# A change to a kernel

A Trainium2 kernel in raw Bass. Each change is traced through the code before it is run; then its result is given, and at the end why.

## The inputs

From the reference program:

~~~python
D_MODEL = 1024
BATCH = 1
SEQ = 2048
DEPTH = 1
GDN_HEAD_DIM = 128
GDN_WIDTH = D_MODEL // 2
GDN_HEADS = GDN_WIDTH // GDN_HEAD_DIM
GDN_CONV = 4
CHUNK = 64
SC_WIDTH = D_MODEL - GDN_WIDTH
SC_GROUPS = 8
SC_CONV = 3
MIX_WIDTH = GDN_WIDTH + SC_WIDTH
IN_COLS = 4 * GDN_WIDTH + 2 * GDN_HEADS + 3 * SC_WIDTH
N_MEM = 256
XATTN_HEADS = 4
XATTN_HEAD_DIM = D_MODEL // XATTN_HEADS
D_FF = ((8 * D_MODEL + 3 * 256 - 1) // (3 * 256)) * 256
EPS = 1e-6
kernel_name = "hybrid_gdn_shortconv_memxattn_block"
_drawn_inputs = setup_inputs
def setup_inputs(seed: int = 0) -> dict:
    key = jax.random.key(seed)
    ks = jax.random.split(key, 24)
    f32 = jnp.float32
    L = DEPTH
    def dense(k, fan_in, shape):
        return jax.random.normal(k, shape, f32) * (fan_in ** -0.5)
    def gain(k, n):
        return 1.0 + 0.02 * jax.random.normal(k, (L, n), f32)
    dt = jnp.exp(jax.random.uniform(ks[5], (L, GDN_HEADS), f32, np.log(1e-3), np.log(1e-1)))
    return {
        "x": jax.random.normal(ks[0], (BATCH, SEQ, D_MODEL), f32),
        "mem": jax.random.normal(ks[1], (BATCH, N_MEM, D_MODEL), f32),
        "norm_mix_g": gain(ks[2], D_MODEL),
        "w_in": dense(ks[3], D_MODEL, (L, D_MODEL, IN_COLS)),
        "conv_qkv_w": dense(ks[4], GDN_CONV, (L, GDN_CONV, 3 * GDN_WIDTH)),
        "a_log": jnp.log(jax.random.uniform(ks[6], (L, GDN_HEADS), f32, 1.0, 16.0)),
        "dt_bias": dt + jnp.log(-jnp.expm1(-dt)),
        "gdn_norm_g": gain(ks[7], GDN_HEAD_DIM),
        "conv_sc_w": dense(ks[8], SC_CONV, (L, SC_CONV, SC_WIDTH)),
        "sc_norm_g": gain(ks[9], SC_WIDTH),
        "w_out": dense(ks[10], MIX_WIDTH, (L, MIX_WIDTH, D_MODEL)),
        "norm_x_g": gain(ks[11], D_MODEL),
        "norm_mem_g": gain(ks[12], D_MODEL),
        "w_xq": dense(ks[13], D_MODEL, (L, D_MODEL, D_MODEL)),
        "w_xk": dense(ks[14], D_MODEL, (L, D_MODEL, D_MODEL)),
        "w_xv": dense(ks[15], D_MODEL, (L, D_MODEL, D_MODEL)),
        "w_xo": dense(ks[16], D_MODEL, (L, D_MODEL, D_MODEL)),
        "norm_ffn_g": gain(ks[17], D_MODEL),
        "w_gate": dense(ks[18], D_MODEL, (L, D_MODEL, D_FF)),
        "w_up": dense(ks[19], D_MODEL, (L, D_MODEL, D_FF)),
        "w_down": dense(ks[20], D_FF, (L, D_FF, D_MODEL)),
        "norm_final_g": 1.0 + 0.02 * jax.random.normal(ks[21], (D_MODEL,), f32),
    }
def setup_inputs(seed=0):
    import zlib
    import numpy as np
    out = dict(_drawn_inputs(seed))
    spreads = {}
    factors = {'gdn_norm_g': 7.845,
     'sc_norm_g': 4.825,
     'norm_x_g': 8.0,
     'norm_mem_g': 8.0,
     'norm_ffn_g': 4.748,
     'norm_final_g': 2.747}
    for name, (base, spread) in spreads.items():
        noise = np.random.default_rng([zlib.crc32(name.encode()), seed]).standard_normal(out[name].shape)
        drawn = base * np.exp(spread * noise) if base else spread * noise
        out[name] = __import__('jax').numpy.asarray(drawn.astype(out[name].dtype))
    for name, factor in factors.items():
        out[name] = (out[name] * factor).astype(out[name].dtype)
    return out
~~~

## The kernel

This version passes the check below. Parts that the changes do not touch are left out, as marked.

~~~python
import concourse.bass as bass
from concourse import mybir
from contextlib import ExitStack
f32 = mybir.dt.float32
f32r = mybir.dt.float32r
ACT = mybir.ActivationFunctionType
ALU = mybir.AluOpType
AX = mybir.AxisListType
P = 128
SEQ = 2048
D = 1024
KT = D // P
HALF = 1024
NHALF = SEQ // HALF
TT = HALF // P
CH = 512
NCH = HALF // CH
NH = 4
HD = 128
# ... lines 20 to 25 stand in the diff
LEVELS = 7
MEM_UNITS = 3 * KT
QKVZ_UNITS = 4 * NH
# ... lines 29 to 41 stand in the diff
    ["p%d" % i for i in range(8, 16)])}
RING = 4
CONSTS = 36
GD = {n: i + 1 for i, n in enumerate(
    "copy a neg min bmin w1 wm eq mx rc l1 l2 l3 sp g b1 b2 gc gl fd nb nn".split())}
# ... lines 47 to 50 left out
ROW_PASSES = KT // 2 + HP + NPAIR
# ... lines 52 to 57 left out
def block_kernel(nc, x, mem, w_units, w_ab, conv_w, sc_w, a_log, dt_bias, gdn_g, sc_g,
                 g_mix, g_mem, g_x, g_ffn, g_fin, out):
    ctx = ExitStack()
    with ctx:
        cursor = [16512]
        def sb(name, shape, dt=f32, at=None):
            size = 4
            for s in shape[1:]:
                size *= s
            size = (size + 31) // 32 * 32
            if at is None:
                at = cursor[0]
                cursor[0] += size
            else:
                at, at_list = at[0], at
                at_list[0] += size
            assert at + size <= 229344, (name, at + size)
            return nc.alloc_sbuf_tensor_at(name, shape, dt, offset=at)
# ... lines 76 to 101 left out
        stat = {k: sb("stat_" + k, [P, 2]) for k in ("ss", "t", "l", "y", "u", "w", "v", "r")}
        act_hi_at = cursor[0]
# ... lines 104 to 112 stand in the diff
        raw_at = cursor[0]
        raw = [sb(f"raw{i}", [P, D]) for i in range(3)]
        overlay = cursor[0]
        prep_raw = raw[0:2] + [sb(f"prep_raw{i}", [P, D], at=[overlay + 24576 + i * 4096])
                               for i in range(2)]
        row_hi = sb("row_hi", [P, 2, HALF], f32r)
        row_lo = sb("row_lo", [P, 2, HALF], f32r)
# ... lines 120 to 123 left out
        xn = sb("xn", [P, 2, D])
        z = [overlay + 32768]
        conv_in = [sb(f"conv_in{i}", [P, 3 + HALF], at=z) for i in range(2)]
        conv_acc = sb("conv_acc", [P, 2, CH], at=z)
# ... lines 128 to 133 stand in the diff
        mix_even_lo = sb("mix_even_lo", [P, 2, HALF], f32r, at=[act_hi_at + 8192])
        junk_last = sb("junk_last", [P, D], at=[act_lo_at])
        result = sb("result", [P, TT, D], at=[act_hi_at])
        mix_first = sb("mix_first", [P, 2, D], at=[act_lo_at])
# ... lines 138 to 174 left out
        z = [temps]
        sg = sb("sg", [P, 2, CH], at=z)
# ... lines 177 to 184 stand in the diff
        def sems(names):
            for n in names.split():
                S[n] = sem(n)
        sems("const_in const_made wab_hi_ready wab_lo_ready gain_in")
# ... lines 189 to 195 stand in the diff
        sems("halo_in conv_step conv_ready halo_out stage_ready st_stored0 st_stored1")
        sems("gct_ready gc_stored ldg ld0 ld1 ldz0 ldz1 sq_ready sqh_ready sql_ready rln_ready rn_ready gu_ready diff_ready egb_ready relu_ready "
# ... lines 198 to 201 left out
        sems("gc_full nrm_full kt_full vt_full gram_full a1t_full y_full xy_full xt_full w_full "
             "vn_full o_full kv_full ont_full")
        sems("sc_full0 sc_full1 scn_full c_out u_ready sc_halo_in sc_halo_out sc_step0 sc_step1 "
             "scy_ready0 scy_ready1 scsq_ready scln_ready scr_ready scyn_ready y_stored")
        sems("row_full0 row_full1 row_out0 row_out1 h_in0 h_in1 h_in2 h_in3 mix_in0 mix_in1 "
             "mix_hi_ready mix_lo_ready")
        sems("s_full mx_step mx_ready p_exp rs_ready p_ready pt_full pt_hi pt_lo")
        sems("gu_full0 gu_full1 sg_ready ga_ready0 ga_ready1 ah_ready al_ready0 al_ready1")
        def bank(b, n=1):
            return PS[:, b:b + n, :] if n > 1 else PS[:, b, :]
        def flat(ap):
            return ap.rearrange("p a b -> p (a b)")
# ... lines 214 to 221 left out
        def even_blocks(t, l):
            return t.rearrange("p h (m e c) -> p (h m) e c", e=2, c=1 << l)[:, :, 0, :]
# ... lines 224 to 242 stand in the diff
            return (row_hi, row_lo)[hl][:, kt - 2, :]
        def tile_no(half, hp, t):
            return (half * HP + hp) * TT + t
        def prep_bank(item):
            kind, i = item[0], int(item[1:])
# ... lines 248 to 250 left out
        def prep_halves(item):
            kind, i = item[0], int(item[1:])
            if kind == "k":
                src = PS[:, i % 2, 0:N_MEM]
                return src, act_hi[:, i, N_MEM:2 * N_MEM], act_lo[:, i, N_MEM:2 * N_MEM]
            b = prep_bank(item)
            if kind == "v":
                cols = slice(2 * N_MEM, 3 * N_MEM)
# ... lines 259 to 269 stand in the diff
        def norm_bank(t):
            return 0 if t == 0 or t % 2 else 2
# ... lines 272 to 292 left out
        def squares_lo(pool, n):
            pool.wait_ge(S["sqh_ready"], n + 1)
            pool.wait_ge(S["nrm_full"], n)
            pool.tensor_tensor(sq_lo[:, :, :, :].rearrange("p a h t -> p (a h t)"),
                               rn[:, :, :, :].rearrange("p a h t -> p (a h t)"),
                               sq_hi[:, :, :, :].rearrange("p a h t -> p (a h t)").bitcast(f32),
                               ALU.subtract).then_inc(S["sql_ready"], 1)
# ... lines 300 to 387 left out
        def load_chunk(act, half, m, par):
            cols = bass.ds(half * HALF + m * P, P)
# ... lines 390 to 496 left out
        def chunk_act(act, half, m, par, j, first, last, split_hi):
            n = half * TT + m
            R = half * 4 + j
            for step in STEPS:
# ... lines 501 to 514 left out
                if step[0] == "y":
# ... lines 516 to 523 left out
                    act.activation(hflat(Tm[:, :, :]), bank(2 if l == 1 else 5)[:, 0:2 * P],
                                   ACT.Copy).then_inc(S["t_ready"], 1)
                if par == 0 and step == "y2":
                    act.wait_ge(S["sc_full0"], R * 3 + 1)
                    act.wait_ge(S["sc_halo_out"], R)
                    act.activation(sc_u[:, 2:2 + CH], bank(0), ACT.Copy).then_inc(S["c_out"], 1)
# ... lines 530 to 564 left out
                if step == "w":
                    act.wait_ge(S["w_full"], n + 1)
                    act.wait_ge(S["vn_full"], n)
                    act.activation(hflat(wt[:, :, :]), bank(7), ACT.Copy).then_inc(S["wt_ready"], 1)
# ... lines 569 to 582 left out
        def end_act(act, half):
# ... lines 584 to 592 left out
            store_sc(act, half, 3, 0)
            store_sc(act, half, 3, 1)
# ... lines 595 to 618 stand in the diff
            act.wait_ge(S["mx_ready"], q + 1)
            act.wait_ge(S["pt_full"], q - 1 if t >= 2 else tile_no(half, hp, 0))
            for e in range(2):
                last = act.activation(pp[:, par, e, :], PS[:, par, e * N_MEM:(e + 1) * N_MEM],
# ... lines 623 to 625 left out
        def att_pt_hi(act, half, hp, t):
            rp = half * ROW_PASSES + R_ATT + hp
            act.wait_ge(S["pt_full"], tile_no(half, hp, t) + 1)
            if t >= 3:
                act.wait_ge(S[f"row_full{(t - 3) % 2}"], rp * 4 + (t - 3) // 2 + 1)
            else:
                for par in range(2):
# ... lines 633 to 650 stand in the diff
                    split_hi(nth_load(half, L_FFN), i - 8, i - 8)
                if 4 <= i < TT + 4:
                    stats(i - 4)
        def ffn_act(act, half, j, split_hi, last):
            R = half * NPAIR + j
            for f in range(2):
                if f == 1:
                    act.wait_ge(S["row_full1"], (half * ROW_PASSES + R_FFN + j) * 4)
                for u in range(2):
                    split_hi(nth_load(half, L_FFN + j * 3 + 1 + f), 2 + 2 * f + u, u)
                for c in range(2):
# ... lines 662 to 666 left out
                    act.wait_ge(S["row_full1"], (half * ROW_PASSES + R_FFN + j) * 4)
# ... lines 668 to 715 left out
            step("sp", lambda: dve.scalar_tensor_tensor(flat(g["t3"]), flat(g["t0"]), 0.0,
                                                        flat(g["t3"]), ALU.max, ALU.add))
# ... lines 718 to 793 left out
        def sc_tap(dve, R, j, c, i):
            w = scw[:, bass.ds(j, 1), i:i + 1].rearrange("p n k -> p (n k)")
            src = sc_u[:, c * CH + i:c * CH + i + CH]
# ... lines 797 to 827 left out
        def chunk_dve(dve, half, m, par, j, first, last):
# ... lines 829 to 833 left out
            for step in STEPS:
# ... lines 835 to 861 left out
                if step[0] == "x":
                    dve.wait_ge(S["xy_full"], n * 6 + l)
                    dve.wait_ge(S["x_ready"], n * LEVELS + l)
                    dve.tensor_tensor(
                        odd_blocks(Xm[:, :, :], l), odd_blocks(Xm[:, :, :], l),
                        bank(4)[:, 0:NH * P // 2].rearrange("p (m c) -> p m c", c=1 << l),
                        ALU.subtract).then_inc(S["x_ready"], 1)
# ... lines 869 to 919 left out
        def end_dve(dve, half):
# ... lines 921 to 923 left out
            sc_normalise(dve, R, 3, 0)
            normalise_o(dve, n)
# ... lines 926 to 937 stand in the diff
            dve.wait_ge(S["s_full"], q + 1)
            if t >= 2:
# ... lines 940 to 954 left out
        def att_pt_lo(dve, half, hp, t):
            dve.wait_ge(S["pt_hi"], tile_no(half, hp, t) + 1)
# ... lines 957 to 1100 left out
                sc_sums(pe, R, 0)
        def att_scores(pe, half, hp, t):
# ... lines 1103 to 1118 stand in the diff
            q = tile_no(half, hp, t)
            pe.wait_ge(S["p_ready"], q + 1)
            pe.wait_ge(S["pt_lo"], q - 1 if t >= 2 else tile_no(half, hp, 0))
            if t == 0 and hp == 0:
                pe.wait_ge(S["row_out1"], (half * ROW_PASSES + R_ATT) * 4)
# ... lines 1124 to 1127 left out
                        pp[:, t % 2, e, s * P:(s + 1) * P], ident[:, :])
            last.then_inc(S["pt_full"], 1)
# ... lines 1130 to 1136 stand in the diff
                ns = slice(nh * CH, (nh + 1) * CH)
                out_ap = PS[:, 4 + 2 * (t % 2) + nh, :]
                for kt in range(4):
                    nc.tensor.matmul(out_ap, pt_hi[:, t % 3, kt, :], vw_part(0, kt)[:, ns],
# ... lines 1141 to 1159 left out
        def _(sp):
            def load_unit(n, source, slot):
                if not isinstance(n, int) or n >= 2:
# ... lines 1163 to 1179 stand in the diff
            for dst, src in ((mem_in[:, :, :], mem.rearrange("(t p) c -> p t c", p=P)), (cw[:, :, :, :], conv_w), (scw[:, :, :], sc_w), (scg[:, :, :], sc_g),
                             (gdng[:, :], gdn_g),
                             (nega[:, :], a_log[0:1, :].broadcast_to([P, NH])),
                             (dtb[:, :], dt_bias[0:1, :].broadcast_to([P, NH]))):
                sp.dma_start(dst, src).then_inc(S["const_in"], 16)
# ... lines 1185 to 1192 stand in the diff
                    if k == 1:
                        sp.wait_ge(S["row_full1"], half * ROW_PASSES * 4)
                        sp.dma_start(gain_mix[:, :], g_mix[0:1, :].broadcast_to([P, D]))\
# ... lines 1196 to 1203 stand in the diff
                    sp.wait_ge(S["pr_full"], PREP[f"t{n - 4 - 2 * KT}"] + 1)
                elif n >= 4:
                    sp.wait_ge(S["w_lo_ready"], n - 3 - KT)
                sp.dma_start(prep_raw[n % 4][:, :], w_units[source, :, :])\
# ... lines 1208 to 1214 stand in the diff
                load_gain(g_x, norm_no(half, 1, 0))
                with sp.Fori(0, 4) as j:
                    for u in range(3):
                        load_unit(unit(half, U_MIX + j * 3 + u), SRC_MIX + j * 3 + u, u)
                for kk in range(KT):
                    load_unit(unit(half, U_OUT + kk), SRC_OUT + kk, kk % 2)
                    if kk == 1:
                        sp.wait_ge(S["oo_ready"], (half + 1) * TT)
                        sp.wait_ge(S["y_stored"], (half + 1) * 16 * 8)
                        sp.wait_ge(S["o_stored"], (half + 1) * 16 * TT)
                        for k in range(2):
                            sp.wait_ge(S[f"mix_in{k}"], (half * KT // 2 + 1) * 16)
                        for k in range(TT // 2):
# ... lines 1228 to 1245 stand in the diff
                    load_unit(unit(half, U_FFN + u), SRC_FFN + u, u % 2)
                with sp.Fori(0, NPAIR - 1) as j:
                    for u in range(6):
                        load_unit(unit(half, U_FFN + 6 + j * 6 + u), SRC_FFN + 6 + j * 6 + u, u % 2)
                load_gain(g_fin, norm_no(half, 3, 0))
            sp.wait_ge(S["out_stored"], NHALF * TT * 16)
        @block.gpsimd
        def _(pool):
# ... lines 1254 to 1264 left out
            pool.memset(raw[2][:, :], 0.0).then_inc(made(), 1)
# ... lines 1266 to 1275 left out
            for lo in (0, 64):
                pool.wait_ge(made(), n)
                pool.memset(group_ones[lo:lo + 64, lo:lo + 64], 1.0).then_inc(made(), 1)
# ... lines 1279 to 1298 left out
            def split_lo(n):
                number, slot, raw_slot = n
                pool.wait_ge(S["w_hi_ready"], number + 1)
# ... lines 1302 to 1307 stand in the diff
                                   w_hi[slot][:, :].bitcast(f32), ALU.subtract)\
                    .then_inc(S["w_lo_ready"], 1)
            pool.tensor_copy(ones_r[:, :], ones[:, :]).then_inc(made(), 1)
            pool.wait_ge(S["wab_hi_ready"], 3)
            pool.tensor_tensor(wab_lo[:, :], raw[2][:, 0:KT * 8 + P], wab_hi[:, :].bitcast(f32),
                               ALU.subtract).then_inc(S["wab_lo_ready"], 1)
# ... lines 1314 to 1319 left out
            with pool.Fori(0, NHALF) as half:
# ... lines 1321 to 1333 left out
                for i in range(KT // 2):
                    for k in range(2):
                        hi = mix_even_hi[:, k, :] if i % 2 == 0 else row_hi[:, k, :]
                        lo = mix_even_lo[:, k, :] if i % 2 == 0 else row_lo[:, k, :]
# ... lines 1338 to 1340 left out
                        pool.tensor_tensor(lo, (mix_first if i == 0 else mixraw)[:, k, :], hi.bitcast(f32), ALU.subtract)\
                            .then_inc(S["mix_lo_ready"], 1)
# ... lines 1343 to 1349 stand in the diff
                        split_lo((unit(half, U_FFN + t - 3), t - 3, t - 3))
                with pool.Fori(0, NPAIR - 1) as j:
# ... lines 1352 to 1354 left out
        @block.scalar
        def _(act):
# ... lines 1357 to 1362 stand in the diff
                    act.wait_ge(S["xn_ready"], no - 1)
                act.activation(squares[:, :], src, ACT.Square, accum_out=stat["ss"][:, par:par + 1])\
# ... lines 1365 to 1368 left out
                act.activation(stat["l"][:, par:par + 1], stat["ss"][:, par:par + 1], ACT.Ln,
                               bias=EPS, scale=1.0 / D).then_inc(S["ln_ready"], 1)
# ... lines 1371 to 1373 left out
            def norm_hi(t, count, b=None):
                b = 4 + 2 * (t % 2) if b is None else b
                act.wait_ge(S[f"tr_full{t % 2}"], count + 1)
                act.activation(act_hi[:, :, t * P:(t + 1) * P],
                               bank(b, 2).rearrange("p b (k t) -> p (b k) t", k=4),
                               ACT.Copy).then_inc(S["tr_hi"], 1)
            def norm_act(half, which, ready):
                def hi(t):
# ... lines 1382 to 1384 left out
                for s in range(TT + 2):
# ... lines 1386 to 1393 left out
                    if s >= 2 and which == 3:
                        t = s - 2
                        act.wait_ge(S["xn_ready"], norm_no(half, 3, t) + 1)
# ... lines 1397 to 1411 left out
            def split_hi_prep(n, slot):
                act.wait_ge(S[PREP_RAW[n % 4]], 16 * (n // 4 + 1))
                act.activation(w_hi[slot][:, :], prep_raw[n % 4][:, :], ACT.Copy)\
                    .then_inc(S["w_hi_ready"], 1)
            for n in range(2 * KT):
                if RING <= n < RING + KT:
                    act.wait_ge(S["pr_full"], n - RING + 1)
                elif n >= RING + KT:
                    act.wait_ge(S["vm_full"], n - RING - KT + 1)
# ... lines 1421 to 1439 left out
            with act.Fori(0, NHALF) as half:
                act.preload_act_table_set("natural_log_exp_and_others")
# ... lines 1442 to 1449 stand in the diff
                        .then_inc(S["ab_out"], 1)
                gates_act(act, half)
                act.preload_act_table_set("silu_and_others")
                with act.Fori(0, NH) as j:
                    R = half * NH + j
                    for u in range(4):
                        split_hi(nth_load(half, L_QKVZ + j * 2 + u // 2 + 1), (u + 2) % 4, u % 2)
                        for c in range(NCH):
                            g = u * 2 + c
                            b = g % 4
                            if u < 3:
# ... lines 1461 to 1464 left out
                                act.activation(conv_in[u % 2][:, 3 + c * CH:3 + (c + 1) * CH],
                                               bank(b), ACT.Copy).then_inc(S[f"qkvz_out{b}"], 1)
# ... lines 1467 to 1484 left out
                for i in range(KT // 2):
                    for k in range(2):
                        kk = 2 * i + k
                        slot = mix_even_hi[:, k, :] if i % 2 == 0 else row_hi[:, k, :]
# ... lines 1489 to 1491 left out
                    if i < KT // 2 - 1:
                        act.wait_ge(S["row_full1"], (half * ROW_PASSES + i) * 4)
# ... lines 1494 to 1499 left out
                    if i < KT // 2 - 1:
                        for k in range(2):
# ... lines 1502 to 1519 stand in the diff
                ffn_act(act, half, NPAIR - 1, split_hi, True)
                act.preload_act_table_set("natural_log_exp_and_others")
# ... lines 1522 to 1654 left out
        def _(pe):
# ... lines 1656 to 1659 left out
            def col_slice(out_ap, slot, c, k, width=CH):
                ks = slice(k * P, (k + 1) * P)
# ... lines 1662 to 1673 left out
            def row_pass(half, rp, n_u, slots, a_hi, a_lo, ready, norm=None, between=None):
                pe.wait_ge(S["w_lo_ready"], n_u + 2)
                for s in range(TT + 2):
                    if s < TT:
# ... lines 1678 to 1680 left out
                        for nh in range(2):
                            ts = slice(t * P, (t + 1) * P)
                            ns = slice(nh * CH, (nh + 1) * CH)
                            out_ap = PS[:, 2 * (t % 2) + nh, :]
# ... lines 1685 to 1701 left out
            def transpose_x(half, t):
                if t == 0:
                    pe.wait_ge(S["p_exp"], tile_no(half, 1, TT))
                if t == 1:
                    pe.wait_ge(S["tr_lo0"], transposed(half, 2) + 1)
                if t == 2:
                    pe.wait_ge(S["pt_lo"], tile_no(half, 1, TT))
                transpose_tile(t, transposed(half, 2) + t // 2, norm_no(half, 2, t), norm_bank(t))
            def ffn_pe(half, j, first):
                R = half * NPAIR + j
                n_u = unit(half, U_FFN + j * 6)
                for f in range(2):
                    pe.wait_ge(S["w_lo_ready"], n_u + 2 * f + 2)
                    for c in range(2):
                        pe.wait_ge(S[f"ga_ready{c}"], R * 2 + f)
                        opening = first and f == 0
                        if opening:
                            pe.wait_ge(S[f"row_out{c}"], (half * ROW_PASSES + R_FFN) * 4)
# ... lines 1720 to 1743 left out
            for u in range(KT):
                b = u % 2
                pe.wait_ge(S["w_lo_ready"], u + 1)
                if u >= 2:
                    pe.wait_ge(S["pr_lo"], PREP[f"k{u - 2}"] + 1)
                for k in range(KT):
                    last = col_slice(PS[:, b, 0:N_MEM], u % RING, 0, k, N_MEM)
                last.then_inc(S["pr_full"], 1)
            pe.wait_ge(S["pr_lo"], KT)
            for k in range(KT):
                n = KT + k
                pe.wait_ge(S["w_lo_ready"], n + 1)
                for u in range(KT):
# ... lines 1757 to 1759 left out
                    if k < KT - 1 and u == KT - 1:
                        last.then_inc(S["vm_full"], 1)
                    if k == KT - 1 and u % 2 == 1:
                        last.then_inc(S["pr_full"], 1)
            def prep_transposes(u):
# ... lines 1765 to 1767 left out
                pe.wait_ge(S["pr_lo"], PREP[f"t{u - 2}" if u >= 2 else f"v{u}"] + 1)
# ... lines 1769 to 1771 left out
                last.then_inc(S["pr_full"], 1)
            def score_weights(i):
                j, kh = i // 2, i % 2
# ... lines 1775 to 1780 stand in the diff
                    for e in range(2):
                        u = 2 * j + e
                        last = three(out_ap, w_hi[u % RING][:, ks], w_lo[u % RING][:, ks],
                                     act_hi[:, u, N_MEM:2 * N_MEM], act_lo[:, u, N_MEM:2 * N_MEM],
                                     e == 0, e == 1)
                last.then_inc(S["pr_full"], 1)
            def out_weights(i):
                j, st = (i - KT) // 2, i % 2
# ... lines 1789 to 1794 stand in the diff
                    for e in range(2):
                        u = 2 * j + e
                        last = three(PS[:, b + nh, :], act_hi[:, u, ss], act_lo[:, u, ss],
                                     w_hi[u % RING][:, ns], w_lo[u % RING][:, ns], e == 0, e == 1)
                last.then_inc(S["pr_full"], 1)
# ... lines 1800 to 1808 left out
            with pe.Fori(0, NHALF) as half:
                for c in range(2):
                    pe.wait_ge(S[f"ga_ready{c}"], half * NPAIR * 2)
# ... lines 1812 to 1817 stand in the diff
                        transpose_tile(t, transposed(half, 0) + t // 2, norm_no(half, 0, t))
                    for par in range(2):
                        pe.wait_ge(S[f"tr_lo{par}"], transposed(half, 0) + 2 + 2 * c)
                    for k in range(KT):
                        ks = slice(k * 8, k * 8 + P)
# ... lines 1823 to 1831 left out
                with pe.Fori(0, NH) as j:
                    R = half * NH + j
                    for u in range(4):
                        n = unit(half, U_QKVZ + j * 4 + u)
                        pe.wait_ge(S["w_lo_ready"], n + 1)
# ... lines 1837 to 1855 left out
                def chunk_pe(m, par, j, first, last):
# ... lines 1857 to 1859 left out
                    for step, fill in zip(STEPS, FILL_FIRST if first else FILL):
                        chunk_step_pe(pe, half, m, par, j, step, first, last)
                        for s in range(done, done + fill):
                            u, c, k = s // (NCH * KT), s // KT % NCH, s % KT
                            if k == 0:
                                if c == 0:
                                    pe.wait_ge(S["w_lo_ready"], n_u + u + 1)
# ... lines 1867 to 1872 left out
                            product = col_slice(PS[:, c, :], u, c, k)
                            if k == KT - 1:
                                product.then_inc(S[f"sc_full{c}"], 1)
# ... lines 1876 to 1890 left out
                for i in range(KT // 2):
                    even = i % 2 == 0
                    hi = [(mix_even_hi if even else row_hi)[:, k, :] for k in (0, 1)]
                    lo = [(mix_even_lo if even else row_lo)[:, k, :] for k in (0, 1)]
# ... lines 1895 to 1942 left out
def kernel(**inputs):
# ... lines 1944 to 1964 left out
    aps = {k: nc.dram_tensor("in_" + k, v.shape, mybir.dt.from_np(v.dtype),
                             kind="ExternalInput").ap() for k, v in arrays.items()}
# ... lines 1967 to 1970 left out
~~~

## The check

Each version is built for the chip and then run in the instruction-level simulator with its race detector on. The run must end, and the outputs must be finite and agree with the reference within bounds. A version can fail by a data race, a semaphore race, a deadlock, NaN or inf, wrong values, a read of memory that it has not written, or a refusal by the build. The simulator fills memory that was never written with NaN and refuses most reads of bytes that still belong to an earlier tile.

## Change 1, to the kernel above

~~~diff
--- before.py
+++ after.py
@@ -20,6 +20,7 @@
 N_MEM = 256
 XH = 4
 XD = D // XH
+HP = XH // 2
 FF = 2816
 NPAIR = FF // (2 * P)
 EPS = 1e-6
@@ -29,13 +30,13 @@
 MIX_UNITS = 3 * 4
 OUT_UNITS = KT
 FFN_UNITS = 6 * NPAIR
-HALF_UNITS = QKVZ_UNITS + MIX_UNITS + OUT_UNITS + FFN_UNITS
+ATT_UNITS = 8 * HP
+HALF_UNITS = QKVZ_UNITS + MIX_UNITS + OUT_UNITS + ATT_UNITS + FFN_UNITS
 SRC_QKVZ = 2 * KT
 SRC_MIX = SRC_QKVZ + QKVZ_UNITS
 SRC_OUT = SRC_MIX + MIX_UNITS
 SRC_ATT = SRC_OUT + OUT_UNITS
 SRC_FFN = SRC_ATT + 4 * XH
-HP = XH // 2
 PREP = {n: i for i, n in enumerate(
     ["k%d" % u for u in range(KT)] + ["v%d" % q for q in range(KT // 2)] +
     "t0 t1 t2 t3 p0 p1 t4 t5 p2 p3 t6 t7 p4 p5 p6 p7".split() +
@@ -104,9 +105,11 @@
         act_hi = sb("act_hi", [P, KT, HALF], f32r)
         act_lo_at = cursor[0]
         act_lo = sb("act_lo", [P, KT, HALF], f32r)
+        w_hi_at = cursor[0]
         w_hi = [sb(f"w_hi{i}", [P, D], f32r) for i in range(RING - 1)]
         slot3 = cursor[0]
         w_hi += [sb("w_hi3", [P, D], f32r)]
+        w_lo_at = cursor[0]
         w_lo = [sb(f"w_lo{i}", [P, D], f32r) for i in range(RING - 1)]
         slot3_lo = cursor[0]
         w_lo += [sb("w_lo3", [P, D], f32r)]
@@ -128,6 +131,10 @@
         stage = sb("stage", [P, 2, CH], at=z)
         ab_t = sb("ab_t", [P, HALF], at=[overlay])
         mem_in = sb("mem_in", [P, 2, D], at=[overlay + 8192])
+        product = sb("product", [P, 4, D], at=[overlay])
+        heads = [[sb(f"heads_{n}{i}", [P, 2, D], f32r, at=[at]) for i, at in enumerate(places)]
+                 for n, places in (("hi", (w_hi_at, overlay + 16384)),
+                                   ("lo", (w_lo_at, overlay + 24576)))]
         junk = sb("junk", [P, D], at=[overlay + 16384])
         junk_x = [sb("junk_x1", [P, D], at=[raw_at + 8192]), sb("junk_x2", [P, D], at=[raw_at + 4096])]
         mix_even_hi = sb("mix_even_hi", [P, 2, HALF], f32r, at=[act_hi_at])
@@ -177,8 +184,7 @@
         aa = sb("aa", [P, 2, CH], at=z)
         PS = ctx.enter_context(nc.psum_tensor("PS", [P, 8, 512], f32))
         qkvz_d = nc.dram_tensor("qkvz_d", [4, NH, P, SEQ], f32, kind="Internal").ap()
-        wq_d = nc.dram_tensor("wq_d", [HP, 2, P, KT, CH], f32, kind="Internal").ap()
-        vw_d = nc.dram_tensor("vw_d", [HP, 4, 2, P, D], f32, kind="Internal").ap()
+        att_d = nc.dram_tensor("att_d", [2 * ATT_UNITS // 2, P, D], f32, kind="Internal").ap()
         gc_d = nc.dram_tensor("gc_d", [SEQ // P, NH * P], f32, kind="Internal").ap()
         mix_d = nc.dram_tensor("mix_d", [KT, P, SEQ], f32, kind="Internal").ap()
         S = {}
@@ -189,7 +195,7 @@
         sems("raw_ready0 raw_ready1 raw_ready2 prep_raw2 prep_raw3 w_hi_ready w_lo_ready")
         sems("ss_ready ln_ready y_ready nstat xn_ready tr_full0 tr_full1 tr_hi tr_lo0 tr_lo1 "
              "out_stored")
-        sems("vm_full pr_full pr_hi pr_lo pr_stored0 pr_stored1 wq_in vw_in")
+        sems("vm_full pr_full pr_hi pr_lo pr_stored0 pr_stored1 pr_stored2 pr_stored3")
         sems("ab_full0 ab_full1 ab_out abt_full gate_step_dve gate_step_act gate_gc_full")
         for b in range(4):
             sems(f"qkvz_full{b} qkvz_out{b}")
@@ -224,19 +230,20 @@
         U_QKVZ = 0
         U_MIX = U_QKVZ + QKVZ_UNITS
         U_OUT = U_MIX + MIX_UNITS
-        U_FFN = U_OUT + OUT_UNITS
+        U_ATT = U_OUT + OUT_UNITS
+        U_FFN = U_ATT + ATT_UNITS
         def unit(half, k):
             return MEM_UNITS + half * HALF_UNITS + k
         L_QKVZ = 0
         L_MIX = L_QKVZ + QKVZ_UNITS // 2
         L_OUT = L_MIX + MIX_UNITS // 3
-        L_FFN = L_OUT + OUT_UNITS // 2
+        L_ATT = L_OUT + OUT_UNITS // 2
+        L_FFN = L_ATT + ATT_UNITS // 2
         HALF_LOADS = L_FFN + FFN_UNITS // 2
         def nth_load(half, before):
             return KT + half * HALF_LOADS + before + 1
         def wq_part(hl, k):
-            slot = (0, 1, 4, 5)[k // 2]
-            return (w_hi, w_lo)[hl][slot][:, (k % 2) * CH:(k % 2 + 1) * CH]
+            return heads[hl][k // 4][:, :, (k % 4) * N_MEM:(k % 4 + 1) * N_MEM]
         def vw_part(hl, kt):
             if kt < 2:
                 return (w_hi, w_lo)[hl][2 + kt][:, :]
@@ -259,11 +266,17 @@
                 return PS[:, b:b + 2, 0:N_MEM], act_hi[:, b:b + 2, cols], act_lo[:, b:b + 2, cols]
             if kind == "t":
                 return flat(bank(b, 2)), w_hi[i % RING][:, :], w_lo[i % RING][:, :]
-            if i < KT:
-                ks, cols = slice(4 * (i % 2), 4 * (i % 2) + 4), slice(3 * N_MEM, 4 * N_MEM)
-                return (bank(b, 2).rearrange("p b (k c) -> p (b k) c", k=2),
-                        act_hi[:, ks, cols], act_lo[:, ks, cols])
-            return flat(bank(b, 2)), row_hi[:, i % 2, :], row_lo[:, i % 2, :]
+            return flat(bank(b, 2)), product[:, i % 4, :], None
+        def att_unit(i):
+            hp, i = i // 8, i % 8
+            if i < 4:
+                return (hp * 2 + i % 2) * 2 + 1 - i // 2
+            return KT + hp * 4 + i - 4
+        def att_halves(i):
+            if i % 8 < 6:
+                slot = (4, 5, 0, 1, 2, 3)[i % 8]
+                return w_hi[slot][:, :], w_lo[slot][:, :]
+            return row_hi[:, i % 8 - 6, :], row_lo[:, i % 8 - 6, :]
         R_OUT, R_ATT, R_FFN = 0, KT // 2, KT // 2 + HP
         def norm_no(half, which, t):
             return 2 + (half * 4 + which) * TT + t
@@ -595,24 +608,17 @@
             store_o(act, half, TT - 1)
         def prep_hi(act, item):
             act.wait_ge(S["pr_full"], PREP[item] + 1)
+            src, hi, lo = prep_halves(item)
             if item[0] == "p":
                 i = int(item[1:])
-                act.wait_ge(S[f"pr_stored{i % 2}"], i // 2 * 32)
-            src, hi, lo = prep_halves(item)
-            act.activation(hi, src, ACT.Copy).then_inc(S["pr_hi"], 1)
+                act.wait_ge(S[f"pr_stored{i % 4}"], i // 4 * 16)
+                act.activation(hi[:, 0:CH], src[:, 0:CH], ACT.Copy).then_inc(S["pr_hi"], 1)
+            else:
+                act.activation(hi, src, ACT.Copy).then_inc(S["pr_hi"], 1)
         def store_product(act, i):
             act.wait_ge(S["pr_hi"], PREP[f"p{i}"] + 1)
             act.wait_ge(S["pr_lo"], PREP[f"p{i}"] + 1)
-            src, hi, lo = prep_halves(f"p{i}")
-            for hl, part in ((0, hi), (1, lo)):
-                if i < KT:
-                    head, kh = i // 2, i % 2
-                    dst = wq_d[head // 2, hl, :, 4 * kh:4 * kh + 4,
-                               head % 2 * N_MEM:(head % 2 + 1) * N_MEM]
-                else:
-                    head, st = (i - KT) // 2, i % 2
-                    dst = vw_d[head // 2, head % 2 * 2 + st, hl, :, :]
-                act.dma_start(dst, part.bitcast(f32)).then_inc(S[f"pr_stored{i % 2}"], 16)
+            act.dma_start(att_d[i, :, :], product[:, i % 4, :]).then_inc(S[f"pr_stored{i % 4}"], 16)
         def att_exp(act, half, hp, t):
             q = tile_no(half, hp, t)
             par = t % 2
@@ -633,18 +639,29 @@
                     act.wait_ge(S[f"row_full{par}"], rp * 4)
             act.activation(flat(pt_hi[:, t % 3, :, :]), bank(2 + t % 2), ACT.Copy)\
                 .then_inc(S["pt_hi"], 1)
-        def att_act(act, half, hp):
+        def att_act(act, half, hp, split_att):
             for i in range(TT + 2):
                 if i < TT:
                     att_exp(act, half, hp, i)
+                if i < 2:
+                    split_att(half, 4 + 2 * i)
+                    split_att(half, 5 + 2 * i)
                 if i >= 2:
                     att_pt_hi(act, half, hp, i - 2)
-        def att_act_norm(act, half, hp, split_hi, stats, hi):
+                if i >= TT:
+                    split_att(half, 2 * i - 8)
+                    split_att(half, 2 * i - 7)
+        def att_act_norm(act, half, hp, split_hi, split_att, stats, hi):
             for i in range(TT + 8):
                 if 8 <= i:
                     hi(i - 8)
                 if i < TT:
                     att_exp(act, half, hp, i)
+                if i < 2:
+                    if i == 0:
+                        act.wait_ge(S["row_full1"], (half * ROW_PASSES + R_ATT + 1) * 4)
+                    split_att(half, 12 + 2 * i)
+                    split_att(half, 13 + 2 * i)
                 if 2 <= i < TT + 2:
                     att_pt_hi(act, half, hp, i - 2)
                 if i in (8, 9):
@@ -926,12 +943,15 @@
             sc_normalise(dve, R, 3, 1)
             output_o(dve, n, TT - 1, 1)
         def prep_lo(dve, item):
-            dve.wait_ge(S["pr_hi"], PREP[item] + 1)
+            src, hi, lo = prep_halves(item)
             if item[0] == "p":
                 i = int(item[1:])
-                dve.wait_ge(S[f"pr_stored{i % 2}"], i // 2 * 32)
-            src, hi, lo = prep_halves(item)
-            dve.tensor_tensor(lo, src, hi.bitcast(f32), ALU.subtract).then_inc(S["pr_lo"], 1)
+                dve.wait_ge(S["pr_full"], PREP[item] + 1)
+                dve.wait_ge(S[f"pr_stored{i % 4}"], i // 4 * 16)
+                dve.tensor_copy(hi[:, CH:D], src[:, CH:D]).then_inc(S["pr_lo"], 1)
+            else:
+                dve.wait_ge(S["pr_hi"], PREP[item] + 1)
+                dve.tensor_tensor(lo, src, hi.bitcast(f32), ALU.subtract).then_inc(S["pr_lo"], 1)
         def att_max(dve, half, hp, t):
             q = tile_no(half, hp, t)
             par = t % 2
@@ -1103,16 +1123,15 @@
             pe.wait_ge(S["p_exp"], tile_no(half, hp, t) - 1 if t >= 2 else tile_no(half, hp, 0))
             pe.wait_ge(S[f"tr_lo{t % 2}"], transposed(half, 1) + t // 2 + 1)
             if t == 0:
-                pe.wait_ge(S["wq_in"], (half * HP + hp + 1) * 128)
+                pe.wait_ge(S["w_lo_ready"], unit(half, U_ATT) + hp * 8 + 4)
                 if hp == 0:
                     pe.wait_ge(S["row_out0"], (half * ROW_PASSES + R_ATT) * 4)
             ts = slice(t * P, (t + 1) * P)
+            out_ap = bank(t % 2).rearrange("p (e s) -> p e s", e=2)
             for k in range(KT):
-                nc.tensor.matmul(bank(t % 2), act_hi[:, k, ts], wq_part(0, k),
-                                 start=k == 0, stop=False)
-                nc.tensor.matmul(bank(t % 2), act_hi[:, k, ts], wq_part(1, k),
-                                 start=False, stop=False)
-                last = nc.tensor.matmul(bank(t % 2), act_lo[:, k, ts], wq_part(0, k),
+                nc.tensor.matmul(out_ap, act_hi[:, k, ts], wq_part(0, k), start=k == 0, stop=False)
+                nc.tensor.matmul(out_ap, act_hi[:, k, ts], wq_part(1, k), start=False, stop=False)
+                last = nc.tensor.matmul(out_ap, act_lo[:, k, ts], wq_part(0, k),
                                         start=False, stop=k == KT - 1)
             last.then_inc(S["s_full"], 1)
         def att_transposes(pe, half, hp, t):
@@ -1130,7 +1149,7 @@
         def att_out(pe, half, hp, t):
             rp = half * ROW_PASSES + R_ATT + hp
             if t == 0:
-                pe.wait_ge(S["vw_in"], (half * HP + hp + 1) * 128)
+                pe.wait_ge(S["w_lo_ready"], unit(half, U_ATT) + hp * 8 + 8)
             pe.wait_ge(S["pt_lo"], tile_no(half, hp, t) + 1)
             pe.wait_ge(S[f"row_out{t % 2}"], rp * 4 + t // 2)
             for nh in range(2):
@@ -1163,17 +1182,11 @@
                     sp.wait_ge(S["w_lo_ready"], n - 1)
                 sp.dma_start(raw[slot][:, :], w_units[bass.ds(source, 1), :, :]
                              .rearrange("n p c -> p (n c)")).then_inc(S[f"raw_ready{slot}"], 16)
-            def load_scores_part(half, hp, pieces):
-                for piece in pieces:
-                    slot = (0, 1, 4, 5)[piece]
-                    for hl, w in ((0, w_hi), (1, w_lo)):
-                        sp.dma_start(w[slot][:, :].bitcast(f32), wq_d[hp, hl, :, 2 * piece:2 * piece + 2, :]
-                                     .rearrange("p k c -> p (k c)")).then_inc(S["wq_in"], 16)
-            def load_out_part(half, hp):
-                for kt in range(4):
-                    for hl in range(2):
-                        sp.dma_start(vw_part(hl, kt).bitcast(f32), vw_d[hp, kt, hl, :, :])\
-                            .then_inc(S["vw_in"], 16)
+            def load_att(half, i):
+                n = unit(half, U_ATT + i)
+                sp.wait_ge(S["w_lo_ready"], n - 1)
+                sp.dma_start(raw[i % 2][:, :], att_d[att_unit(i), :, :])\
+                    .then_inc(S[f"raw_ready{i % 2}"], 16)
             def load_gain(g, before):
                 sp.wait_ge(S["xn_ready"], before)
                 sp.dma_start(gain[:, :], g[0:1, :].broadcast_to([P, D])).then_inc(S["gain_in"], 16)
@@ -1185,8 +1198,7 @@
             sp.dma_start(gain[:, :], g_mem[0:1, :].broadcast_to([P, D])).then_inc(S["gain_in"], 16)
             sp.wait_ge(S["const_made"], 9)
             sp.dma_start(raw[2][:, 0:KT * 8], w_ab).then_inc(S["const_in"], 16)
-            def load_x(half):
-                for k in range(TT // 2):
+            def load_x(half, k):
                     sp.wait_ge(S["xn_ready"], half * (norm_no(0, 3, 2 * k + 1) + 1))
                     sp.dma_start(h[:, 2 * k:2 * k + 2, :], x[half * TT + 2 * k:half * TT + 2 * k + 2, :, :]
                                  .rearrange("n p c -> p n c")).then_inc(S[f"h_in{k}"], 16)
@@ -1196,8 +1208,8 @@
                             .then_inc(S["gain_in"], 16)
             for n in range(4 * KT):
                 source = n if n < 2 * KT else SRC_ATT + (n % KT) // 2 * 4 + n % 2 + (2 if n >= 3 * KT else 0)
-                if n == 3 * KT:
-                    load_x(0)
+                if KT <= n < KT + 4:
+                    load_x(0, n - KT)
                 if 4 <= n < 2 * KT + 4:
                     sp.wait_ge(S["w_lo_ready"], n - 3)
                 elif 2 * KT + 4 <= n < 3 * KT + 4:
@@ -1208,7 +1220,8 @@
                     .then_inc(S[PREP_RAW[n % 4]], 16)
             for half in range(NHALF):
                 if half > 0:
-                    load_x(half)
+                    for k in range(TT // 2):
+                        load_x(half, k)
                 with sp.Fori(0, NH) as j:
                     for u in range(4):
                         load_unit(unit(half, U_QKVZ + j * 4 + u), SRC_QKVZ + j * 4 + u, u % 2)
@@ -1228,18 +1241,12 @@
                             sp.dma_start(h[:, 2 * k:2 * k + 2, :],
                                          x[half * TT + 2 * k:half * TT + 2 * k + 2, :, :]
                                          .rearrange("n p c -> p n c")).then_inc(S[f"h_in{k}"], 16)
-                        for k in range(2):
-                            sp.wait_ge(S[f"pr_stored{k}"], 16 * 16)
-                        load_scores_part(half, 0, (2, 3))
-                sp.wait_ge(S["row_full1"], (half * ROW_PASSES + KT // 2 - 1) * 4)
-                load_scores_part(half, 0, (0, 1))
-                sp.wait_ge(S["row_full1"], (half * ROW_PASSES + KT // 2) * 4)
-                load_out_part(half, 0)
-                load_gain(g_ffn, norm_no(half, 2, 0))
-                sp.wait_ge(S["s_full"], tile_no(half, 1, 0))
-                load_scores_part(half, 1, range(4))
-                sp.wait_ge(S["row_full1"], (half * ROW_PASSES + R_ATT + 1) * 4)
-                load_out_part(half, 1)
+                for k in range(4):
+                    sp.wait_ge(S[f"pr_stored{k}"], 4 * 16)
+                for i in range(ATT_UNITS):
+                    if i == 10:
+                        load_gain(g_ffn, norm_no(half, 2, 0))
+                    load_att(half, i)
                 for u in range(6):
                     if u == 1:
                         sp.wait_ge(S["ss_ready"], norm_no(half, 2, 3) + 1)
@@ -1302,6 +1309,11 @@
                 pool.tensor_tensor(w_lo[slot][:, :], raw[raw_slot][:, :],
                                    w_hi[slot][:, :].bitcast(f32), ALU.subtract)\
                     .then_inc(S["w_lo_ready"], 1)
+            def att_lo(half, i):
+                hi, lo = att_halves(i)
+                pool.wait_ge(S["w_hi_ready"], unit(half, U_ATT) + i + 1)
+                pool.tensor_tensor(lo, raw[i % 2][:, :], hi.bitcast(f32), ALU.subtract)\
+                    .then_inc(S["w_lo_ready"], 1)
             def split_lo_prep(number, slot):
                 pool.wait_ge(S["w_hi_ready"], number + 1)
                 pool.tensor_tensor(w_lo[slot][:, :], prep_raw[slot][:, :],
@@ -1343,7 +1355,11 @@
                     if i < KT // 2 - 1:
                         for k in range(2):
                             split_lo((unit(half, U_OUT + 2 * i + k + 2), (2 * i + k + 2) % 4, k))
+                for i in range(4):
+                    att_lo(half, i)
                 newtons(pool, half, 1)
+                for i in range(4, ATT_UNITS):
+                    att_lo(half, i)
                 for t in range(TT):
                     newton(pool, norm_no(half, 2, t), t % 2)
                     if t in (3, 4):
@@ -1357,6 +1373,10 @@
             def split_hi(load, slot, raw_slot):
                 act.wait_ge(S[f"raw_ready{raw_slot}"], 16 * load)
                 act.activation(w_hi[slot][:, :], raw[raw_slot][:, :], ACT.Copy)\
+                    .then_inc(S["w_hi_ready"], 1)
+            def split_att(half, i):
+                act.wait_ge(S[f"raw_ready{i % 2}"], 16 * nth_load(half, L_ATT + i // 2))
+                act.activation(att_halves(i)[0], raw[i % 2][:, :], ACT.Copy)\
                     .then_inc(S["w_hi_ready"], 1)
             def norm_stats(src, squares, par, no):
                 if not isinstance(no, int) or no >= 2:
@@ -1442,8 +1462,8 @@
                 norm_act(half, 0, lambda t: act.wait_ge(S[f"h_in{t // 2}"], 32 * half + 16))
                 for u in range(2):
                     split_hi(nth_load(half, L_QKVZ), u, u)
-                for k in range(2):
-                    act.wait_ge(S[f"pr_stored{k}"], 16 * 16)
+                for k in range(4):
+                    act.wait_ge(S[f"pr_stored{k}"], 4 * 16)
                 for c in range(NCH):
                     act.wait_ge(S[f"ab_full{c}"], half + 1)
                     act.activation(ab_t[:, c * CH:(c + 1) * CH], PS[:, c, :], ACT.Copy)\
@@ -1502,18 +1522,24 @@
                             act.wait_ge(S["mix_lo_ready"], half * KT + 2 * i + k + 1)
                             load_mix(act, half, 2 * i + 2 + k)
                 act.wait_ge(S["mix_lo_ready"], (half + 1) * KT)
+                for i in range(2):
+                    split_att(half, i)
                 act.wait_ge(S["row_full1"], (half * ROW_PASSES + KT // 2 - 1) * 4)
+                for i in range(2, 4):
+                    split_att(half, i)
                 norm_act(half, 1, lambda t: act.wait_ge(
                     S[f"row_out{t % 2}"], (half * ROW_PASSES + KT // 2 - 1) * 4 + t // 2 + 1))
-                att_act(act, half, 0)
+                att_act(act, half, 0, split_att)
                 def stats(t):
+                    if t == 0:
+                        act.wait_ge(S["w_lo_ready"], unit(half, U_ATT) + ATT_UNITS)
                     act.wait_ge(S[f"row_out{t % 2}"],
                                 (half * ROW_PASSES + R_ATT + 1) * 4 + t // 2 + 1)
                     norm_stats(h[:, t, :], junk_x[1] if t < 4 else junk, t % 2,
                                norm_no(half, 2, t))
                 def hi(t):
                     norm_hi(t, transposed(half, 2) + t // 2, norm_bank(t))
-                att_act_norm(act, half, 1, split_hi, stats, hi)
+                att_act_norm(act, half, 1, split_hi, split_att, stats, hi)
                 act.preload_act_table_set("silu_and_others")
                 with act.Fori(0, NPAIR - 1) as j:
                     ffn_act(act, half, j, split_hi, False)
@@ -1775,6 +1801,7 @@
                 b = prep_bank(f"p{i}")
                 pe.wait_ge(S["pr_lo"], PREP[f"t{2 * j + 1}"] + 1)
                 pe.wait_ge(S["pr_lo"], PREP[f"p{i - 2}" if i >= 2 else f"v{2 + i}"] + 1)
+                pe.wait_ge(S["pr_hi"], PREP[f"p{i - 2}" if i >= 2 else f"v{2 + i}"] + 1)
                 for k in range(4):
                     out_ap = PS[:, b + k // 2, (k % 2) * N_MEM:(k % 2 + 1) * N_MEM]
                     ks = slice((4 * kh + k) * P, (4 * kh + k + 1) * P)
@@ -1789,6 +1816,7 @@
                 b = prep_bank(f"p{i}")
                 pe.wait_ge(S["w_lo_ready"], 2 * KT + 2 * j + 2)
                 pe.wait_ge(S["pr_lo"], PREP[f"p{i - 2}"] + 1)
+                pe.wait_ge(S["pr_hi"], PREP[f"p{i - 2}"] + 1)
                 ss = slice(2 * N_MEM + st * P, 2 * N_MEM + (st + 1) * P)
                 for nh in range(2):
                     ns = slice(nh * CH, (nh + 1) * CH)
@@ -1812,6 +1840,7 @@
                 for par in range(2):
                     pe.wait_ge(S[f"row_out{par}"], half * ROW_PASSES * 4)
                 pe.wait_ge(S["pr_lo"], len(PREP))
+                pe.wait_ge(S["pr_hi"], len(PREP))
                 pe.wait_ge(S["wab_lo_ready"], 1)
                 for c in range(NCH):
                     for t in range(6 * c, 6 + 2 * c):
~~~

### Trace

1. Hunks in order.
- Constants: `HP` moves up; `ATT_UNITS` = 16; `HALF_UNITS` grows by 16.
- SBUF aliases: `product` at overlay (16384 bytes), `heads` hi/lo over `w_hi_at`, `w_lo_at`, overlay+16384, overlay+24576.
- DRAM `att_d` [16,P,D] replaces `wq_d`, `vw_d`.
- Four `pr_stored` semaphores replace two; `wq_in`, `vw_in` go.
- `U_ATT`, `L_ATT`, `wq_part`, `prep_halves`, `att_unit`, `att_halves`.
- `prep_hi`, `store_product`, `prep_lo`: a product goes out as one fp32 copy, half by ScalarE, half by VectorE.
- `att_act`, `att_act_norm`: weight splits woven in.
- `att_scores`, `att_out`: waits become `w_lo_ready`; the rhs of `att_scores` is strided.
- sync: `load_att`, `load_x` per k and moved earlier.
- gpsimd `att_lo`; scalar `split_att` and new waits; tensor `pr_hi` waits.

2. Constants and counts. U_QKVZ 0, U_MIX 16, U_OUT 28, U_ATT 36, U_FFN 52. Loads on raw 0 and 1: QKVZ 8, MIX 4, OUT 4, ATT 8, so `L_ATT` = 16 and `L_FFN` = 24. Sixteen attention units alternate `raw[i % 2]`, eight each. The counts agree.

3. Aliases. Does `heads[0][0]` ([P,2,D], 8192 bytes) equal `w_hi[0]`, `w_hi[1]`? Both are allocated consecutively from `w_hi_at`, 4096 each: yes, and likewise lo. `heads` index 1 must equal slots 4 and 5, whose allocation is left out; `row_hi` and `row_lo` fill overlay..16384, so overlay+16384 for hi and +24576 for lo is consistent, though not printed. `product` covers exactly `row_hi` plus `row_lo`, hence also `mem_in` and `ab_t`. No new cursor space is taken. The name `product` is reassigned inside `chunk_pe` only, a local there.

4. Does `product` overwrite `mem_in` too early? p0 waits `pr_full` for its item, after the k and v products whose operands come from the normalised memory. The order closes it. The slots 0..3 are reused: p4 waits `pr_stored0` >= 16, p8 >= 32, p12 >= 48, on both ScalarE and VectorE. The p4 store cannot be in flight beside p0's, so the level 16 can come only from p0. Final value 64 = `4 * 16`, awaited before `ab_t` and before the att loads.

5. Halves of one product: `src[:, 0:CH]` is bank b, `src[:, CH:D]` is bank b+1. ScalarE and VectorE thus use different banks; the Trainium skill's PSUM page makes same-bank access of two engines the error. Since `pr_lo` no longer implies `pr_hi` for p items, who relied on it? `score_weights` and `out_weights` gain `pr_hi` waits on p{i-2}; the first-half opening gains `pr_hi` >= len(PREP); `store_product` already waits both. `prep_transposes` waits a t or v item, where `pr_lo` still follows `pr_hi`. Its bank map is left out, but t4 waits only t2, which precedes p0, so t and p could not share banks before either.

6. Layout. p{i} for i < 8 holds head i//2, kh = i%2, four blocks of 256 columns. `att_unit`: 0→1 (head 0, kh 1), 1→3 (head 1, kh 1), 2→0, 3→2. Slots 4,5,0,1. `wq_part(hl,k)` takes `heads[hl][k // 4]`, block k%4, giving [P,2,256]: k=0 reads slots 0,1 with kh 0, k=7 reads slots 4,5 block 3. The output is viewed as (e s), matching `pp` use. For hp=1, i=8→5, head 2 kh 1: right. Units 4..7→8..11 go to slots 2,3, row 0,1, matching kt = 2*(head%2)+st. The f32r operands are written by ScalarE and GpSimd as f32r.

7. Split order against unit order. ScalarE: 0,1; 2,3; 4,5 and 6,7 at i=0,1; at i=8: 2*8-8 = 8,9; at i=9: 10,11; then 12,13,14,15; then FFN. GpSimd: 0..3, `newtons`, 4..15, then norm-2 newtons and FFN. Each semaphore increases in unit order.

8. Are slots free when rewritten? Slots 4,5 first: `split_att(0)` waits `raw_ready0`, whose DMA sits behind `oo_ready`, `y_stored`, `o_stored` on sync, the old guard. Slots 0,1: `row_full1` after pass 2 (units 4,5 sit there). Slots 2,3 and row: after `norm_act`, which waits every `row_out` of pass 3. Hp 1, slots 4,5,0,1: after `att_exp(7)`, hence after the last score. Slots 2,3 and row: `row_full1` >= (…+R_ATT+1)*4, after the last `att_out` of hp 0. GpSimd writes lo only after `w_hi_ready`.

9. Does raw[1] collide with `junk_x[1]` at raw_at+4096? `stats(0)` first waits `w_lo_ready` of all 16 units, and the FFN load u=1 waits `ss_ready` for t=3. Which scratch `norm_act(half, 1, …)` uses is left out; the names `junk_x1`, `junk_x2`, with `junk_x[1]` used for norm 2, suggest raw[2] for norm 1, which no attention load touches.

10. Deadlock? load 4 waits unit 2's lo, done before `newtons`; load 6 waits lo 4, after `newtons`, which ScalarE's finished `norm_act` feeds. At i=10 `load_gain` waits all norm-1 `xn_ready`, already past. Scores of hp 1 need units 8..11, split after `att_pt_hi(6)` and `(7)`, which need only hp 0 work. The row_full1 wait needs `pt_lo(7)`, whose `pt_hi(7)` is issued earlier. No cycle.

11. Early `load_x`: can `gain_mix` raise `gain_in` during the memory norm's wait? Its DMA is issued at n=9, after `w_lo_ready` >= 5 at n=8. Split 4 waits `pr_full` >= 1, so k0 ran and the memory norm had consumed its gain. The address of `gain_mix` and `h` is left out; after that point only projections and transposes differ from n=24, and none printed writes there.

12. Weighing: no printed line fails. The riskiest new access is the ScalarE write of hp 1 weights over live slots, closed by `att_exp(7)` and the `row_full1` wait. What remains is the unseen norm-1 scratch and the slot 4/5 addresses. The forecast is a pass.

Verdict before the run: it passes the check (chance of passing: 85 in 100).

### Result

The version read memory that it had not written, or went out of bounds.

~~~text
RuntimeError: Attempt to read data for sbuf tensor heads_hi0_121 (id: 78) accessed memory that's potentially conflicting with
  - w_hi0_93 (line 76, 
~~~

## Trying a fix

The message, cut after "(line 76,", says that a read through `heads_hi0_121` touched bytes which the simulator still assigns to `w_hi0_93`. `wq_part` reads `heads`, but `att_halves` hands ScalarE and GpSimd `w_hi[slot]` and `w_lo[slot]` with slots 4, 5, 0, 1 for units 0 to 3. Thus no line writes `heads`, and the first matmul of `att_scores`, with k = 0, reads `heads[0][0]` over `w_hi[0]`. Equal addresses do not pass ownership on. The change's new `wq_part` and `att_halves` together set it off. A repair must write those units under the name that the scores read. `heads[..][1]` and the lo copies have the same slip, so `att_halves` is the one place for all four. `vw_part` reads the tensors that units 4 to 7 write, so these stay.

~~~diff
--- before.py
+++ after.py
@@ -274,6 +274,9 @@
             return KT + hp * 4 + i - 4
         def att_halves(i):
+            if i % 8 < 4:
+                pair = 1 - i % 8 // 2
+                return heads[0][pair][:, i % 2, :], heads[1][pair][:, i % 2, :]
             if i % 8 < 6:
-                slot = (4, 5, 0, 1, 2, 3)[i % 8]
+                slot = i % 8 - 2
                 return w_hi[slot][:, :], w_lo[slot][:, :]
             return row_hi[:, i % 8 - 6, :], row_lo[:, i % 8 - 6, :]
~~~

Units 0 and 1 now land in `heads[..][1]`, units 2 and 3 in `heads[..][0]`, at the row `i % 2`, so both writers and the scores share one tensor. Bytes, counts and waits are unchanged, and GpSimd subtracts from the same name. Later users of `w_hi[0]` and `w_hi[1]` write them first. Remaining risks are the left-out addresses of slots 4 and 5, the norm-1 scratch, and a race that this read hid; they look smaller than the cure. Chance of passing: 85 in 100.

The patched version passed the check.

The run confirms that writing units 0 to 3 through `heads` satisfies the check; the patched version was not run on a chip. The patch renames operands and adds no order, so it quiets the check while the program does the same. "Bytes, counts and waits are unchanged" rests, for slots 4 and 5, on left-out addresses. It gives up nothing. The try's "A repair must write those units under the name that the scores read" is too strict, since the reads can move to the written name instead: `wq_part` could return `w_hi` and `w_lo` slots, with each score matmul split per head.

## Why change 1 failed

The deciding rule comes from the text of the check: it refuses most reads of bytes that still belong to an earlier tile. The message names two tensors over the same bytes, and the pass after the renaming shows that the owner is the tensor through which the bytes were written, not whichever tensor has that address. Before the change one name served both the load and the matmul. The semaphores already order these writes before the reads, so on a chip the same bytes would likely be read correctly; not run.

The trace in hindsight. Step 3 has the addresses of slots 0 and 1 right but stopped short. It asked "Does `heads[0][0]` ([P,2,D], 8192 bytes) equal `w_hi[0]`, `w_hi[1]`?", confirmed equal addresses and closed there. Step 6 then took "`wq_part(hl,k)` takes `heads[hl][k // 4]`" together with "Slots 4,5,0,1" as one memory, and accepted the operands because engines wrote them as f32r. Both assumed that an alias at the same offset may be read after a write under the other name. Listing the writers of `heads` would have shown none among the printed lines. The passing kernel's `wq_part` returned `(w_hi, w_lo)[hl][slot]`, and its load wrote `w[slot]`, the same tensors, which is what protected it.

Step 12's "no printed line fails" is false: `wq_part` gives the matmul a tensor that no printed line writes. Step 12 named the rewrite of live slots as the riskiest access, but the first read under the new name came earlier.

To carry over. When a change adds a second tensor at an existing offset and moves reads to it, check that the writes go through that same tensor; equal addresses and ordered semaphores do not satisfy this checker.
